# A change to a kernel

A Trainium2 kernel in Tile. Each change is traced through the code before it is run; then its result is given, and at the end why.

## The inputs

From the reference program:

~~~python
D_MODEL = 1024
BATCH = 1
SEQ = 256
DEPTH = 2
N_A = DEPTH // 2
N_B = DEPTH - N_A
N_HEADS = 8
HEAD_DIM = D_MODEL // (2 * N_HEADS)
V_DIM = 2 * HEAD_DIM
CONV_WIDTH = 3
N_GROUPS = 4
EXPERTS_PER_GROUP = 4
N_EXPERTS = N_GROUPS * EXPERTS_PER_GROUP
TOP_K = 2
D_EXPERT = D_MODEL // 2
Q_BLOCK = 128
EPS = 1e-6
NEG_INF = -1e30
kernel_name = "yoco_shortconv_diffattn_hmoe_adaln"
_drawn_inputs = setup_inputs
def setup_inputs(seed: int = 0) -> dict:
    key = jax.random.key(seed)
    ks = iter(jax.random.split(key, 40))
    D = D_MODEL
    f32 = jnp.float32
    def nrm(shape, s):
        return jax.random.normal(next(ks), shape, f32) * s
    return {
        "x": nrm((BATCH, SEQ, D), 1.0),
        "c": nrm((BATCH, D), 1.0),
        "mod_w": nrm((DEPTH, D, 6 * D), 0.5 * D ** -0.5),
        "mod_b": nrm((DEPTH, 6 * D), 0.02),
        "norm_mix_g": 1.0 + nrm((DEPTH, D), 0.02),
        "norm_ffn_g": 1.0 + nrm((DEPTH, D), 0.02),
        "conv_in_w": nrm((N_A, D, 3 * D), D ** -0.5),
        "conv_w": nrm((N_A, CONV_WIDTH, D), CONV_WIDTH ** -0.5),
        "conv_b": nrm((N_A, D), 0.02),
        "conv_out_w": nrm((N_A, D, D), D ** -0.5),
        "kv_mod_w": nrm((D, 2 * D), 0.5 * D ** -0.5),
        "kv_mod_b": nrm((2 * D,), 0.02),
        "kv_norm_g": 1.0 + nrm((D,), 0.02),
        "kv_w": nrm((D, 2 * D), D ** -0.5),
        "q_w": nrm((N_B, D, D), D ** -0.5),
        "lam_q1": nrm((N_B, HEAD_DIM), 0.1),
        "lam_k1": nrm((N_B, HEAD_DIM), 0.1),
        "lam_q2": nrm((N_B, HEAD_DIM), 0.1),
        "lam_k2": nrm((N_B, HEAD_DIM), 0.1),
        "subln_g": 1.0 + nrm((N_B, V_DIM), 0.02),
        "o_w": nrm((N_B, D, D), D ** -0.5),
        "router_group_w": nrm((DEPTH, D, N_GROUPS), D ** -0.5),
        "router_group_b": nrm((DEPTH, N_GROUPS), 0.01),
        "router_exp_w": nrm((DEPTH, D, N_EXPERTS), D ** -0.5),
        "router_exp_b": nrm((DEPTH, N_EXPERTS), 0.01),
        "exp_w1": nrm((DEPTH, N_EXPERTS, D, D_EXPERT), D ** -0.5),
        "exp_w3": nrm((DEPTH, N_EXPERTS, D, D_EXPERT), D ** -0.5),
        "exp_w2": nrm((DEPTH, N_EXPERTS, D_EXPERT, D), D_EXPERT ** -0.5),
        "final_norm_g": 1.0 + nrm((D,), 0.02),
    }
def setup_inputs(seed=0):
    import zlib
    import numpy as np
    out = dict(_drawn_inputs(seed))
    spreads = {}
    factors = {'norm_mix_g': 3.212,
     'norm_ffn_g': 3.769,
     'conv_b': 6.073,
     'kv_mod_b': 5.704,
     'kv_norm_g': 8.0,
     'lam_q1': 4.506,
     'lam_k1': 5.762,
     'lam_q2': 4.751,
     'lam_k2': 8.0,
     'subln_g': 7.807,
     'router_group_b': 6.49,
     'router_exp_b': 7.587,
     'final_norm_g': 2.743}
    for name, (base, spread) in spreads.items():
        noise = np.random.default_rng([zlib.crc32(name.encode()), seed]).standard_normal(out[name].shape)
        drawn = base * np.exp(spread * noise) if base else spread * noise
        out[name] = __import__('jax').numpy.asarray(drawn.astype(out[name].dtype))
    for name, factor in factors.items():
        out[name] = (out[name] * factor).astype(out[name].dtype)
    return out
~~~

## The kernel

This version passes the check below. Parts that the changes do not touch are left out, as marked.

~~~python
import math
from contextlib import ExitStack
import concourse.bass as bass
import concourse.tile as tile
from concourse import mybir
from concourse._compat import with_exitstack
from concourse.masks import make_identity
F32 = mybir.dt.float32
FR = mybir.dt.float32r
BF16 = mybir.dt.bfloat16
I32 = mybir.dt.int32
ALU = mybir.AluOpType
AF = mybir.ActivationFunctionType
AX = mybir.AxisListType
PSUM = bass.MemoryType.PSUM
D = 1024
S = 256
K = 8
NH = 8
NE = 16
CAP = 64
EPS = 1e-6
LAMBDA_INIT = 0.8 - 0.6 * math.exp(-0.3)
NW = 15
NT = 11
LA = 3
OV = 3, 6
@with_exitstack
def tile_yoco_trunk(ctx: ExitStack, tc: tile.TileContext,
                    x, c, mod_w, mod_b, norm_mix_g, norm_ffn_g, conv_in_w, conv_w, conv_b,
                    conv_out_w, kv_mod_w, kv_mod_b, kv_norm_g, kv_w, q_w, lam_q1, lam_k1,
                    lam_q2, lam_k2, subln_g, o_w, router_group_w, router_group_b,
                    router_exp_w, router_exp_b, exp_w1, exp_w3, exp_w2, final_norm_g, out):
    nc = tc.nc
    PE, V, A, G = nc.tensor, nc.vector, nc.scalar, nc.gpsimd
    const = ctx.enter_context(tc.tile_pool(name="const", bufs=1))
    wp = ctx.enter_context(tc.tile_pool(name="wp", bufs=NW))
    bigp = ctx.enter_context(tc.tile_pool(name="bigp", bufs=4))
    rowp = ctx.enter_context(tc.tile_pool(name="rowp", bufs=2))
    p2k = ctx.enter_context(tc.tile_pool(name="p2k", bufs=NT))
    p1 = ctx.enter_context(tc.tile_pool(name="p1", bufs=1))
    sm = ctx.enter_context(tc.tile_pool(name="sm", bufs=1))
    acc = ctx.enter_context(tc.tile_pool(name="acc", bufs=8, space=PSUM))
    ctx.enter_context(tc.manual_schedule())
    def ps(name):
        return acc.tile([128, 512], F32, name=name, tag="acc")
    def hi_part(hi, a):
        A.activation(hi, a, AF.Copy)
    def lo_part(eng, lo, a, hi):
        eng.tensor_tensor(lo, a, hi.bitcast(F32), op=ALU.subtract)
    def t2k(name, dt=F32, n=512):
        return p2k.tile([128, n], dt, name=name, tag="t2k")
    def pk(w):
        return w.rearrange("(p k) f -> p k f", p=128)
    def kp(w):
        return w.rearrange("(k p) f -> p k f", p=128)
    def half(h):
        return slice(512 * h, 512 * h + 512)
    stream = []
    def add(*ks, n=2):
        for i in range(n):
            for key, src in ks:
                m = src.shape[1] // n
                stream.append((key, i * m, src[:, i * m:i * m + m]))
    def mod_chunk(l, v, h):
        add((("mod", l, v, h), pk(mod_w[l][:, half(2 * v + h)])))
    def pair(l, n, last=False):
        es = (2 * n, 2 * n + 1)
        add(*((("w1", l, e), pk(exp_w1[l, e])) for e in es))
        add(*((("w3", l, e), pk(exp_w3[l, e])) for e in es), n=4 if last else 2)
        if last:
            for h in range(2):
                add(*((("w2", l, e, h), pk(exp_w2[l, e])[:, :, half(h)]) for e in es), n=2 + 2 * h)
        else:
            add(*((("w2", l, e), pk(exp_w2[l, e])) for e in es))
    for v in range(2):
        for h in range(2):
            mod_chunk(0, v, h)
    CIN = [(blk, j) for j in range(2) for blk in "cvb"]
# ... lines 80 to 91 left out
    for h in range(4):
        add((("kv", h), pk(kv_w[:, half(h)])))
        if h < 2:
            mod_chunk(1, 0, h)
            if h == 1:
                mod_chunk(1, 1, 0)
        else:
            mod_chunk(1, (1, 2)[h - 2], (1, 0)[h - 2])
    for h, vs in enumerate((((2, 1),), ((3, 0), (3, 1)))):
# ... lines 101 to 110 left out
    where, size, tiles = {}, {}, {}
    for i, (key, k0, src) in enumerate(stream):
        where[key, k0] = i
        size[key] = src.shape[1]
    nxt = [0]
    part = [None, 2048]
    def upto(n):
        while nxt[0] < min(n, len(stream)):
            key, k0, src = stream[nxt[0]]
            kn, fn = src.shape[1:]
            if kn * fn < 2048:
                if part[1] == 2048:
                    part[:] = [wp.tile([128, 2048], F32, name="w"), 0]
                w = part[0][:, part[1]:part[1] + kn * fn].rearrange("p (n f) -> p n f", n=kn)
                part[1] += kn * fn
            else:
                w = wp.tile([128, kn, fn], F32, name="w")
            nc.sync.dma_start(w, src)
            tiles[key, k0] = w
            nxt[0] += 1
    def W(key, k, n=1):
        k0 = k - k % size[key]
        upto(where[key, k0] + 1)
        w = tiles[key, k0]
        return w[:, k - k0, :] if n == 1 else w[:, k - k0:k - k0 + n, :]
    prepared, order = {}, []
    def prepare(n):
        while len(prepared) < min(n, len(order)):
            kk = order[len(prepared)]
            w = W(*kk)
            hi, lo = t2k("whi", FR), t2k("wlo", FR)
            hi_part(hi, w)
            lo_part(V if kk[1] % 4 == 1 and kk[0] not in (("q", 1), ("o", 0), ("o", 1)) else G, lo, w, hi)
            prepared[kk] = hi, lo
    def parts(key, k):
        prepare(order.index((key, k)) + LA)
        return prepared[key, k]
    class Proj:
        def __init__(self, key, xh, xl, across, name):
            self.key, self.xh, self.xl, self.across = key, xh, xl, across
            self.p = [ps(name), ps(name)]
            if across:
                for p in self.p:
                    PE.matmul(p, lhsT=zero.to_broadcast([128, 128]), rhs=zero.to_broadcast([128, 512]),
                              start=True, stop=False)
        def step(self, k, tts=(0, 1)):
            wh, wl = parts(self.key, k)
            xh, xl = self.xh(k), self.xl(k)
            for i, (w, x) in enumerate(((wh, xh), (wh, xl), (wl, xh))):
                first, last = k + i == 0, k + i == K + 1
                if self.across:
                    for b in range(4):
                        PE.matmul(self.p[b // 2][:, 256 * (b % 2):256 * (b % 2) + 256],
                                  lhsT=w[:, 128 * b:128 * b + 128], rhs=x,
                                  start=False, stop=last and b % 2 == 1)
                else:
                    for tt in tts:
                        PE.matmul(self.p[tt], lhsT=x[:, 128 * tt:128 * tt + 128], rhs=w,
                                  start=first, stop=last)
    xs = const.tile([128, 2, D], F32, name="xs")
    for tt in range(2):
        nc.sync.dma_start(xs[:, tt], x[0, 128 * tt:128 * tt + 128, :])
    R = const.tile([42, 512], F32, name="R")
# ... lines 174 to 185 left out
    ident = const.tile([128, 128], F32, name="ident")
    make_identity(nc, ident)
    neghalf = const.tile([128, 16], F32, name="neghalf")
    G.memset(neghalf, -0.5)
    sel4 = const.tile([128, 1], F32, name="sel4")
# ... lines 191 to 193 left out
    zero = const.tile([128, 1], BF16, name="zero")
    G.memset(zero, 0.0)
    ones = const.tile([128, 128], F32, name="ones")
    G.memset(ones, 1.0)
    iot = const.tile([128, 128], F32, name="iot")
    G.iota(iot, pattern=[[1, 128]], base=0, channel_multiplier=0,
           allow_small_or_imprecise_dtypes=True)
    tri = const.tile([128, 128], F32, name="tri")
# ... lines 202 to 204 left out
    low4 = const.tile([128, 4, 4], F32, name="low4")
# ... lines 206 to 208 left out
    tmp = wp.tile([128, 2048], F32, name="w")
# ... lines 210 to 217 left out
    rb = const.tile([128, 2, 20], F32, name="rb")
# ... lines 219 to 230 left out
    Rc = const.tile([128, K, 21], F32, name="Rc")
    V.tensor_copy(Rc, pcol[:, 0:21 * K].rearrange("p (k v) -> p k v", k=K))
    cact = const.tile([128, K], F32, name="cact")
    A.activation(cact, Rc[:, :, 20], AF.Silu)
    def gemv_pe(key):
        p = ps("pg")
        for i in range(2):
            for j in range(4):
                PE.matmul(p[32 * j:32 * j + 32], lhsT=cact[:, 4 * i + j:4 * i + j + 1].to_broadcast([128, 32]), rhs=W(key, 4 * i + j),
                          start=i == 0, stop=i == 1)
        g = t2k("gsb")
        A.activation(g, p, AF.Copy)
        return g, sel4
    def gemv_v(key):
        g = t2k("gsb")
        def op(k):
            if k == 0:
                V.tensor_scalar(g, W(key, 0), cact[:, 0:1], None, op0=ALU.mult)
            else:
                V.scalar_tensor_tensor(g, W(key, k), cact[:, k:k + 1], g, op0=ALU.mult, op1=ALU.add)
        def add_bias(r):
            V.scalar_tensor_tensor(g[0:42], R, ident[0:42, r:r + 1], g[0:42], op0=ALU.mult, op1=ALU.add)
        return g, ones[:, 0:1], op, add_bias
    waiting, running, ready = [], [], []
    def step(n):
        for _ in range(n):
# ... lines 257 to 271 left out
    def finish(age=0):
        while ready and ready[0][1] >= age:
            ready.pop(0)[0].finish()
    def tick(n):
        step(n)
        for t in ready:
            t[1] += 1
        finish(3)
    class Cols:
        def __init__(self, keys):
            self.keys, self.pc = list(keys), None
            self.part = []
        def next_key(self):
            return self.keys[len(self.part)]
        def finish(self):
            if self.pc is None:
                self.pc = sm.tile([128, K], F32, name="pcs", bufs=4)
                self.h = 0
            g, s = self.part[self.h]
            p = ps("pc")
            rng = slice(64 * self.h, 64 * self.h + 64)
            for k in range(K):
                PE.matmul(p[rng, k:k + 1], lhsT=g[:, k::8], rhs=s, start=True, stop=True)
            V.tensor_copy(self.pc[rng], p[rng, 0:K])
            self.h += 1
    class Row:
        def __init__(self, l, v):
            self.l, self.v = l, v
            self.row = rowp.tile([128, D], F32, name="row")
            self.part, self.h = [], 0
        def next_key(self):
            return "mod", self.l, self.v, len(self.part)
        def bias(self, h):
            return 12 * self.l + 2 * self.v + h
        def finish(self):
            g, s = self.part[self.h]
            p = ps("pr")
            if s is sel4:
                row_bias(p, self.bias(self.h), start=True, stop=False)
            PE.matmul(p, lhsT=s.to_broadcast([128, 128]), rhs=g, start=s is not sel4, stop=True)
            A.activation(self.row[:, half(self.h)], p, AF.Copy)
            self.h += 1
    def pe_start(task):
        task.part.append(gemv_pe(task.next_key()))
    def at_once(task):
        pe_start(task)
        task.finish()
    def mod_cols(l, v):
        return Cols([("mod", l, v, h) for h in range(2)])
    def shift_scale(prefix, csh, csc, v, gidx):
        sh = const.tile([128, K], F32, name=prefix + "sh")
        V.tensor_add(sh, csh.pc, Rc[:, :, v])
        gsc = const.tile([128, K], F32, name=prefix + "gs")
        V.scalar_tensor_tensor(gsc, csc.pc, 1.0, Rc[:, :, v + 1], op0=ALU.add, op1=ALU.add)
        V.tensor_mul(gsc, gsc, Rc[:, :, gidx])
        return sh, gsc
    def row_bias(p, r, **kw):
        PE.matmul(p, lhsT=ident[0:42, r:r + 1].to_broadcast([42, 128]), rhs=R, **kw)
    class Norm:
        def __init__(self):
            self.ss = sm.tile([128, 2, 2], F32, name="ss", bufs=2)
        def square(self, tt, h):
            A.activation(t2k("sq"), xs[:, tt, half(h)], AF.Square, accum_out=self.ss[:, tt, h:h + 1])
        def rstd(self):
            ms = sm.tile([128, 2], F32, name="ms", bufs=2)
            V.tensor_add(ms, self.ss[:, :, 0], self.ss[:, :, 1])
            V.tensor_scalar(ms, ms, 1.0 / D, EPS, op0=ALU.mult, op1=ALU.add)
            rstd = sm.tile([128, 2], F32, name="rstd", bufs=2)
            G.tensor_tensor(rstd, ms, neghalf[:, 0:2], op=ALU.pow)
            return rstd
        def apply(self):
            rstd = self.rstd()
            xn = bigp.tile([128, 2, D], F32, name="xn", tag="big")
            V.tensor_scalar(xn[:, 0], xs[:, 0], rstd[:, 0:1], None, op0=ALU.mult)
            A.activation(xn[:, 1], xs[:, 1], AF.Copy, scale=rstd[:, 1:2])
            return xn
    def transposed(xn, k2):
        p = ps("ph")
        for kk in range(2):
            for tt in range(2):
                PE.transpose(p[:, 256 * kk + 128 * tt:256 * kk + 128 * tt + 128],
                             xn[:, tt, 2 * k2 + kk::8], ident)
        return p
    def pairs(p):
        return p.rearrange("p (k t) -> p k t", k=2)
    def modulate(h, mod, k, on_v, src=None):
        sh, gsc = mod
        src = h if src is None else src
        if on_v:
            V.tensor_scalar(h, src, gsc[:, k:k + 1], sh[:, k:k + 1], op0=ALU.mult, op1=ALU.add)
        else:
            A.activation(h, src, AF.Identity, scale=gsc[:, k:k + 1], bias=sh[:, k:k + 1])
    def split(xh, xl, x, eng):
        hi_part(xh, x)
        lo_part(eng, xl, x, xh)
    def route(l, hT, fill):
        lp = ps("lp")
        for i in range(2):
            for j in range(4):
                PE.matmul(lp[32 * j:32 * j + 32, 0:S], lhsT=rw[:, l, 4 * i + j, :],
                          rhs=hT[:, 4 * i + j, :], start=i == 0, stop=i == 1)
        lq = p2k.tile([128, S], F32, name="lq", tag="t2k")
        V.tensor_copy(lq, lp[:, 0:S])
        lt = ps("lt")
        for tt in range(2):
            PE.transpose(lt[:, 128 * tt:128 * tt + 128], lq[:, 128 * tt:128 * tt + 128], ident)
        fill()
        lg = sm.tile([128, 2, 20], F32, name="lg")
        V.tensor_reduce(lg, lt[:, 0:S].rearrange("p (t j n) -> p t n j", t=2, j=4)[:, :, 0:20],
                        axis=AX.X, op=ALU.add)
        V.tensor_add(lg, lg, rb[:, None, l, :].to_broadcast([128, 2, 20]))
        r4 = lg.rearrange("p t (g e) -> p (t g) e", e=4)
        b4 = [128, 10, 4, 4]
        mine, other = r4[:, :, :, None].to_broadcast(b4), r4[:, :, None, :].to_broadcast(b4)
        ahead = p1.tile(b4, F32, name="ahead", tag="ohc", bufs=4)
        tie = p1.tile(b4, F32, name="tie", tag="ohc", bufs=4)
        V.tensor_tensor(ahead, other, mine, op=ALU.is_gt)
        V.tensor_tensor(tie, other, mine, op=ALU.is_equal)
        V.tensor_mul(tie, tie, low4[:, None, :, :].to_broadcast(b4))
        V.tensor_add(ahead, ahead, tie)
        rank = sm.tile([128, 2, 20], F32, name="rank")
        V.tensor_reduce(rank.rearrange("p t (g e) -> p (t g) e", e=4), ahead, axis=AX.X, op=ALU.add)
        ohg = sm.tile([128, 2, 4], F32, name="ohg")
        V.tensor_scalar(ohg, rank[:, :, 0:4], 1.0, None, op0=ALU.is_lt)
        sel = sm.tile([128, 3, NE], F32, name="sel")
        for t in range(2):
            V.scalar_tensor_tensor(sel[:, t].rearrange("p (g e) -> p g e", g=4),
                                   rank[:, t, 4:20].rearrange("p (g e) -> p g e", g=4), 2.0,
                                   ohg[:, t, :, None].to_broadcast([128, 4, 4]),
                                   op0=ALU.is_lt, op1=ALU.mult)
        pp = ps("pp")
        PE.matmul(pp[:, 0:32], lhsT=tri, rhs=sel[:, 0:2].rearrange("p t e -> p (t e)"),
                  start=True, stop=False)
        PE.matmul(pp[:, 16:32], lhsT=ones, rhs=sel[:, 0], start=False, stop=True)
        fill()
        m5 = sm.tile([128, 10, 1], F32, name="m5")
        V.tensor_reduce(m5, r4, axis=AX.X, op=ALU.max)
        ex = sm.tile([128, 2, 20], F32, name="ex")
        e4 = ex.rearrange("p t (g e) -> p (t g) e", e=4)
        V.tensor_sub(e4, r4, m5.to_broadcast([128, 10, 4]))
        A.activation(ex, ex, AF.Exp)
        if l == 0:
            A.activation(lsum, lsum, AF.Exp)
        posm = sm.tile([128, 2, NE], F32, name="posm")
        V.scalar_tensor_tensor(posm.rearrange("p t e -> p (t e)"), pp[:, 0:32], 1.0,
                               sel[:, 0:2].rearrange("p t e -> p (t e)"), op0=ALU.add, op1=ALU.mult)
        V.tensor_scalar(posm, posm, -1.0, None, op0=ALU.add)
        G.tensor_tensor(sel[:, 2], sel[:, 0], sel[:, 1], op=ALU.add)
        def weights():
            V.scalar_tensor_tensor(ex[:, :, 4:20], rank[:, :, 4:20], 2.0, ex[:, :, 4:20],
                                   op0=ALU.is_lt, op1=ALU.mult)
            den = sm.tile([128, 2, 5], F32, name="den")
            V.tensor_reduce(den.rearrange("p t g -> p (t g)"), e4, axis=AX.X, op=ALU.add)
            V.reciprocal(den, den)
            V.tensor_mul(ohg, ohg, den[:, :, 1:5])
            V.tensor_mul(ohg, ohg, den[:, :, 0:1].to_broadcast([128, 2, 4]))
            comb = sm.tile([128, 2, NE], F32, name="comb")
            c4 = [128, 2, 4, 4]
            V.tensor_mul(comb.rearrange("p t (g e) -> p t g e", g=4),
                         ex[:, :, 4:20].rearrange("p t (g e) -> p t g e", g=4),
                         ohg[:, :, :, None].to_broadcast(c4))
            return comb
        return posm, weights, sel[:, 2]
    def most(tot):
        pp = ps("pp")
        PE.matmul(pp[:, 0:16], lhsT=ones, rhs=tot, start=True, stop=True)
        cnt = sm.tile([128, 1], F32, name="cnt")
        V.tensor_reduce(cnt, pp[:, 0:16], axis=AX.X, op=ALU.max)
        cnti = sm.tile([128, 1], I32, name="cnti")
        V.tensor_copy(cnti, cnt)
        return cnti
    class Gather:
        def __init__(self, m, xhl, posm, comb, mod):
            self.m, self.xhl, self.comb, self.mod = m, xhl, comb, mod
            self.oh = p1.tile([128, 2, 4, CAP], FR, name="ohe")
            for tt in range(2):
                V.tensor_tensor(self.oh[:, tt], iot[:, None, 0:CAP].to_broadcast([128, 4, CAP]),
                                posm[:, tt, 4 * m:4 * m + 4][:, :, None].to_broadcast([128, 4, CAP]),
                                op=ALU.is_equal)
            self.xg = bigp.tile([128, K, 4 * CAP], F32, name="xg", tag="big")
        def part(self, k4):
            for k2 in range(2 * k4, 2 * k4 + 2):
                p = ps("pgx")
                for kk in range(2):
                    k, i = 2 * k2 + kk, 0
                    for tt in range(2):
                        for x in self.xhl:
                            PE.matmul(p[:, 256 * kk:256 * kk + 256], lhsT=x[:, tt, k::8],
                                      rhs=self.oh[:, tt].rearrange("p e s -> p (e s)"),
                                      start=i == 0, stop=i == 3)
                            i += 1
                for kk in range(2):
                    k = 2 * k2 + kk
                    modulate(self.xg[:, k], self.mod, k, kk == 0, p[:, 256 * kk:256 * kk + 256])
        def back(self):
            oh = self.oh.bitcast(F32)
            self.st = p2k.tile([128, 2, S], FR, name="sct", tag="t2k")
            self.cs = sm.tile([128, 2], F32, name="cs", bufs=2)
            p, pc = ps("psc"), ps("pcs")
            for i in range(2):
                o = [oh[:, tt, 2 * i:2 * i + 2].rearrange("p e s -> p (e s)") for tt in range(2)]
                for tt in range(2):
                    PE.transpose(p[:, 256 * i + 128 * tt:256 * i + 128 * tt + 128], o[tt], ident)
                e = 4 * self.m + 2 * i
                for tt in range(2):
                    PE.matmul(pc[:, 2 * i:2 * i + 2], lhsT=o[tt], rhs=self.comb[0][:, tt, e:e + 2],
                              start=tt == 0, stop=tt == 1)
            A.activation(self.st, p.rearrange("p (i t) -> p i t", i=2), AF.Copy)
            for i in range(2):
                r = slice(64 * i, 64 * i + 64)
                A.activation(self.cs[r], pc[r, i:4:2], AF.Copy)
    def moe_up(l, n, xg, nm, mid=None):
        es = (2 * n, 2 * n + 1)
        p = ps("p" + nm)
        for k in range(K):
            for i in range(2):
                c = 64 * (2 * (n % 2) + i)
                PE.matmul(p[64 * i:64 * i + 64], lhsT=xg[:, k, c:c + 64],
                          rhs=W((nm, l, es[i]), k), start=k == 0, stop=k == K - 1)
            if k == 3 and mid is not None:
                mid()
        return p
    def moe_hid(pw1, pw3):
        s = t2k("silu")
        A.activation(s, pw1, AF.Silu)
        V.tensor_mul(s, s, pw3)
        return s
    def moe_hid_T(hid):
        p = ps("pht")
        for k in range(4):
            PE.transpose(p[:, 128 * k:128 * k + 128], hid[:, k::4], ident)
        hT = p2k.tile([128, 4, 128], F32, name="hidT", tag="t2k")
        A.activation(hT, p.rearrange("p (k s) -> p k s", k=4), AF.Copy)
        return hT
    def moe_down(l, n, hT, cs, row, st):
        es = (2 * n, 2 * n + 1)
        ys = []
        py = [ps("py") for _ in range(2)]
        last = l == 1 and n == 7
        for h, k in [(h, k) for h in range(2) for k in range(4)]:
            for i in range(2):
                w = W(("w2", l, es[i], h), k) if last else W(("w2", l, es[i]), k)[:, half(h)]
                PE.matmul(py[h][64 * i:64 * i + 64], lhsT=hT[:, k, 64 * i:64 * i + 64],
                          rhs=w, start=k == 0, stop=k == 3)
            if last and (h, k) == (1, 1):
                moe_scatter(ys, st, then1, (0,))
            if k == 3:
                y = t2k("y")
                V.scalar_tensor_tensor(y, py[h], cs[:, n % 2:n % 2 + 1], row[:, half(h)],
                                       op0=ALU.mult, op1=ALU.mult)
                if n == 7:
                    ys.append((y,))
                else:
                    ys.append((t2k("yh", FR), t2k("yl", FR)))
                    split(*ys[h], y, G)
        return ys, st
    def moe_scatter(ys, st, then=None, hs=(0, 1)):
        for h in hs:
            for tt in range(2):
                p = ps("psx")
                sel = st[:, 128 * tt:128 * tt + 128]
                if len(ys[h]) == 1:
                    PE.matmul(p, lhsT=sel.bitcast(F32), rhs=ys[h][0], start=True, stop=True)
                else:
                    for i, v in enumerate(ys[h]):
                        PE.matmul(p, lhsT=sel, rhs=v, start=i == 0, stop=i == 1)
                V.tensor_add(xs[:, tt, half(h)], xs[:, tt, half(h)], p)
                if then is not None:
                    then(tt, h)
    def moe_overflow(l, xhl, posm, comb, cnti, sh, gsc, row):
        v = nc.values_load(cnti[0:1, 0:1], min_val=0, max_val=S)
        with tc.If(v > CAP):
            with tc.For_i(0, NE, 1) as ei:
                pc = sm.tile([128, 2, 1], F32, name="ovp")
                cc = sm.tile([128, 2, 1], F32, name="ovc")
                V.tensor_copy(pc, posm[:, :, bass.ds(ei, 1)])
                V.tensor_copy(cc, comb[:, :, bass.ds(ei, 1)])
                pb = sm.tile([128, 2, 1], F32, name="ovb")
                oh = p1.tile([128, 2, 128], FR, name="ovo", tag="ohe")
                sc = p1.tile([128, 2, 128], F32, name="ovs", tag="ohc", bufs=4)
                xg = wp.tile([128, K, 128], F32, name="w")
                st = p2k.tile([128, S], F32, name="ovst", tag="t2k")
                wt = wp.tile([128, 2 * D], F32, name="w")
                wt2 = wp.tile([128, D], F32, name="w")
                shd = p2k.tile([128, 2, 128], F32, name="ovsl", tag="t2k")
                s, hd = shd[:, 0], shd[:, 1]
                y = t2k("ovy0"), t2k("ovy1")
                for b in range(2):
                    lo = CAP + 128 * b
                    V.tensor_scalar(pb, pc, float(-lo), None, op0=ALU.add)
                    for tt in range(2):
                        V.tensor_scalar(oh[:, tt], iot[:, 0:128], pb[:, tt], None, op0=ALU.is_equal)
                        V.tensor_scalar(sc[:, tt], oh[:, tt].bitcast(F32), cc[:, tt], None, op0=ALU.mult)
                    for k4 in range(2):
                        p = ps("ovg")
                        for kk in range(4):
                            for i, a in enumerate(xhl):
                                for tt in range(2):
                                    PE.matmul(p[:, 128 * kk:128 * kk + 128],
                                              lhsT=a[:, tt, 4 * k4 + kk::8], rhs=oh[:, tt],
                                              start=i + tt == 0, stop=i + tt == 2)
                        for kk in range(4):
                            k = 4 * k4 + kk
                            V.tensor_scalar(xg[:, k], p[:, 128 * kk:128 * kk + 128],
                                            gsc[:, k:k + 1], sh[:, k:k + 1],
                                            op0=ALU.mult, op1=ALU.add)
                    p = ps("ovt")
                    for tt in range(2):
                        PE.transpose(p[:, 128 * tt:128 * tt + 128], sc[:, tt], ident)
                    V.tensor_copy(st, p[:, 0:S])
                    py = [ps("ovy"), ps("ovy")]
                    for fb in range(4):
                        fs = slice(128 * fb, 128 * fb + 128)
                        w1 = wt[:, 0:D].rearrange("p (k f) -> p k f", k=K)
                        w3 = wt[:, D:2 * D].rearrange("p (k f) -> p k f", k=K)
                        w2 = wt2
                        nc.sync.dma_start(w1, exp_w1[l, bass.ds(ei, 1), :, fs].rearrange(
                            "e (p k) f -> p (e k) f", p=128))
                        nc.sync.dma_start(w3, exp_w3[l, bass.ds(ei, 1), :, fs].rearrange(
                            "e (p k) f -> p (e k) f", p=128))
                        nc.sync.dma_start(w2, exp_w2[l, bass.ds(ei, 1), fs, :].rearrange(
                            "e p f -> p (e f)"))
                        p = ps("ovh")
                        for j, w in enumerate((w1, w3)):
                            for k in range(K):
                                PE.matmul(p[:, 128 * j:128 * j + 128], lhsT=w[:, k, :],
                                          rhs=xg[:, k, :], start=k == 0, stop=k == K - 1)
                        A.activation(s, p[:, 0:128], AF.Silu)
                        V.tensor_mul(hd, s, p[:, 128:256])
                        for h in range(2):
                            PE.matmul(py[h], lhsT=hd, rhs=w2[:, half(h)],
                                      start=fb == 0, stop=fb == 3)
                    for h in range(2):
                        V.tensor_mul(y[h], py[h], row[:, half(h)])
                    for h in range(2):
                        for tt in range(2):
                            p = ps("ovsx")
                            PE.matmul(p, lhsT=st[:, 128 * tt:128 * tt + 128], rhs=y[h],
                                      start=True, stop=True)
                            V.tensor_add(xs[:, tt, half(h)], xs[:, tt, half(h)], p)
    def moe(l, norm, sh, gsc, row, fill, then):
        xn = norm.apply()
        fill()
        hT = bigp.tile([128, K, S], F32, name="hT", tag="big")
        for k2 in range(K // 2):
            p = transposed(xn, k2)
            for kk in range(2):
                modulate(hT[:, 2 * k2 + kk], (sh, gsc), 2 * k2 + kk, kk == 0, p[:, 256 * kk:256 * kk + 256])
        xhl = [bigp.tile([128, 2, D], FR, name=n, tag="big") for n in ("xh", "xl")]
        for h in range(2):
            split(*(v[:, :, half(h)] for v in xhl), xn[:, :, half(h)], G)
        posm, comb, tot = route(l, hT, fill)
        comb = [comb]
        gs = {}
        def gather(n, stage):
            if n > 6:
                return
            if stage == 0:
                gs[n] = gs[n + 1] = Gather(n // 2, xhl, posm, comb, (sh, gsc))
            gs[n].part(stage)
        def rest():
            gather(0, 1)
            comb[0] = comb[0]()
        gather(0, 0)
        late = None
        for n in range(8):
            last = l == 1 and n == 7
            if last:
                upto(len(stream))
            g = gs[n]
            pw1 = moe_up(l, n, g.xg, "w1", rest if n == 0 else None)
            if n in (5, 6):
                fill()
            if last and late is not None:
                moe_scatter(*late)
            pw3 = moe_up(l, n, g.xg, "w3")
            hid = moe_hid(pw1, pw3)
            if late is not None and not last:
                moe_scatter(*late)
            if n == 0:
                fill()
                g.back()
            hT = moe_hid_T(hid)
            gather(n - n % 2 + 2, n % 2)
            late = moe_down(l, n, hT, g.cs, row, g.st[:, n % 2])
            if n % 2 and n < 7:
                gs[n + 1].back()
            if n == max(0, OV[l] - 2):
                cnti = most(tot)
            if l == 0 and n == 7:
                prepare(len(prepared) + 3)
            if n == OV[l]:
                moe_scatter(*late)
                late = None
                upto(len(stream) if l else where[("w1", l, 2 * n + 2), 0] + NW - 3)
                moe_overflow(l, xhl, posm, comb[0], cnti, sh, gsc, row)
        moe_scatter(*late, then, (1,) if l == 1 else (0, 1))
    norm = Norm()
    for tt in range(2):
        for h in range(2):
            norm.square(tt, h)
    xn = norm.apply()
    hT = bigp.tile([128, K, S], F32, name="hT", tag="big")
    for k2 in range(K // 2):
        A.activation(hT[:, 2 * k2:2 * k2 + 2], pairs(transposed(xn, k2)), AF.Copy)
    csh, csc = mod_cols(0, 0), mod_cols(0, 1)
    for t in (csh, csc):
        for _ in range(2):
            at_once(t)
    order.extend((("cin", *c), k) for c in CIN for k in range(K))
    order.extend((("cout", h), k) for h in range(2) for k in range(K))
    prepare(2)
    amod = shift_scale("a0", csh, csc, 0, 14)
    hTh, hTl = (bigp.tile([128, K, S], FR, name=n, tag="big") for n in ("hTh", "hTl"))
    for k in range(0, K + 2, 2):
        if k < K:
            for kk in (k, k + 1):
                modulate(hT[:, kk], amod, kk, True)
            hi_part(hTh[:, k:k + 2], hT[:, k:k + 2])
        if k > 0:
            lo_part(V, hTl[:, k - 2:k], hT[:, k - 2:k], hTh[:, k - 2:k])
    rw = const.tile([128, 2, K, 32], F32, name="rw")
    G.memset(rw, 0.0)
# ... lines 695 to 697 left out
    lsum = const.tile([128, 2], F32, name="lsum")
    V.tensor_mul(lamv[:, 0:4:2], lamv[:, 0:4:2], lamv[:, 1:4:2])
    V.tensor_reduce(lsum, lamv[:, 0:4:2], axis=AX.X, op=ALU.add)
    pcv = ps("pcv")
    PE.transpose(pcv[:, 0:33], C33, ident[0:33, 0:33])
    cw = const.tile([128, 33], F32, name="cw")
# ... lines 704 to 706 left out
    waiting.extend(t for t in (rowa, csh, csc) for _ in range(2))
    yT = bigp.tile([128, K, S], F32, name="yT", tag="big")
    yTh, yTl = hTh, hTl
    for i, (blk, j) in enumerate(CIN):
        if blk == "c":
            czs = bigp.tile([128, 2, 4, S], F32, name="czs", tag="big")
            cs, zs = czs[:, 0], czs[:, 1]
        pr = Proj(("cin", blk, j), lambda k: hTh[:, k], lambda k: hTl[:, k], True, "pci")
        for k in range(K):
# ... lines 716 to 719 left out
        for b2 in range(2):
            pv = pr.p[b2].rearrange("p (b t) -> p b t", b=2)
            bs = slice(2 * b2, 2 * b2 + 2)
            if blk == "c":
                A.activation(cs[:, bs], pv, AF.Copy)
            elif blk == "v":
                V.tensor_mul(zs[:, bs], pv, cs[:, bs])
                for b in (2 * b2, 2 * b2 + 1):
                    ch = 4 * j + b
                    zc = cs[:, b]
                    V.tensor_scalar(zc, zs[:, b], cw[:, 16 + ch:17 + ch],
                                    cw[:, 24 + ch:25 + ch], op0=ALU.mult, op1=ALU.add)
                    for d in (1, 2):
                        t = 2 - d
                        V.scalar_tensor_tensor(zc[:, d:S], zs[:, b, 0:S - d], cw[:, 8 * t + ch:8 * t + ch + 1],
                                               zc[:, d:S], op0=ALU.mult, op1=ALU.add)
            else:
                V.tensor_mul(yT[:, 4 * j + 2 * b2:4 * j + 2 * b2 + 2], pv, cs[:, bs])
    for k in (4, 6):
        split(yTh[:, k:k + 2], yTl[:, k:k + 2], yT[:, k:k + 2], V)
    def residual(p, row, norm, tt, h):
        t = t2k("t")
        V.tensor_mul(t, p, row.row[:, half(h)])
        (V if h else G).tensor_tensor(xs[:, tt, half(h)], xs[:, tt, half(h)], t, op=ALU.add)
        norm.square(tt, h)
    step(100)
    finish()
    sh, gsc = shift_scale("f0", csh, csc, 3, 16)
    rowf = Row(0, 5)
    waiting.append(rowf)
# ... lines 750 to 755 left out
        for tt in range(2):
# ... lines 757 to 763 left out
    def fill0():
        if fl:
            fl.pop(0)()
# ... lines 767 to 770 left out
    order.extend((("o", h), k) for h in range(2) for k in range(6, 8))
    moe(0, norm, sh, gsc, rowf.row, fill0, normB.square)
    xn = normB.apply()
    hh, hl = (bigp.tile([128, K, S], FR, name=n, tag="big") for n in ("hh", "hl"))
    qh = wp.tile([128, K, S], F32, name="w")
    ph = [transposed(xn, k2) for k2 in range(K // 2)]
    kvh = []
    for k2 in range(K // 2 + 1):
        if k2 < K // 2:
            kvh.append(pairs(t2k("kvh")))
            for kk in range(2):
                modulate(kvh[k2][:, kk], kvmod, 2 * k2 + kk, True, ph[k2][:, 256 * kk:256 * kk + 256])
            hi_part(hh[:, 2 * k2:2 * k2 + 2], kvh[k2])
        if k2 > 0:
            ks = slice(2 * k2 - 2, 2 * k2)
            lo_part(V, hl[:, ks], kvh[k2 - 1], hh[:, ks])
    kT = bigp.tile([128, NH, S], F32, name="kT", tag="big")
    vv = bigp.tile([128, 2, D], F32, name="vv", tag="big")
    scratch = wp.tile([128, 2048], F32, name="w")
# ... lines 790 to 799 left out
    waiting.extend(t for t in (csh, csc, rowa, fsh) for _ in range(2))
    for j in range(4):
        pr = Proj(("kv", j), lambda k: hh[:, k], lambda k: hl[:, k], j < 2, "pkv")
        for k in range(K):
            pr.step(k)
            tick(1 + k % 2 if j < 3 else 1)
            if j == 0 and k < K // 2:
                A.activation(qh[:, 2 * k:2 * k + 2], pairs(ph[k]), AF.Copy)
            if (j, k) == (3, 0):
                while len(csc.part) < 2:
                    step(1)
                finish()
                qmod = shift_scale("a1", csh, csc, 6, 15)
                for kk in range(K):
                    modulate(qh[:, kk], qmod, kk, kk % 3 != 2)
            if j == 3:
# ... lines 816 to 827 left out
    nlam = sm.tile([128, 1], F32, name="nlam")
    V.scalar_tensor_tensor(nlam, lsum[:, 1:2], -LAMBDA_INIT, lsum[:, 0:1], op0=ALU.add, op1=ALU.subtract)
    subc = sm.tile([128, 1], F32, name="subc")
    V.tensor_scalar(subc, cw[:, 32:33], 1.0 - LAMBDA_INIT, None, op0=ALU.mult)
    qT = wp.tile([128, NH, S], F32, name="w")
# ... lines 833 to 835 left out
    def q_chunk(j):
        return Proj(("q", j), lambda k: hh[:, k], lambda k: hl[:, k], True, "pq")
    def q_done(j, pr):
        for u in range(2):
            h = 4 * j + 2 * u
            A.activation(qT[:, h:h + 2], pr.p[u].rearrange("p (b t) -> p b t", b=2), AF.Copy)
    biases = {}
    def head_bias(h):
        biases[h] = p1.tile([128, S], F32, name="bias", tag="ohc", bufs=4)
        G.tensor_scalar(biases[h], dist, 2.0 ** (-8.0 * (h + 1) / NH), None, op0=ALU.mult)
    def scores(h):
        scs[h] = ps("psc0"), ps("psc1")
        for qb in (1, 0):
            for i, p in enumerate(scs[h]):
                PE.matmul(p[:, cols[qb]], lhsT=qT[64 * i:64 * i + 64, h, 128 * qb:128 * qb + 128],
                          rhs=kT[64 * i:64 * i + 64, h, 0:128 * (qb + 1)], start=True, stop=True)
    def biased(h):
        pr = prb[:, h % 2]
        st = sts[h] = sm.tile([128, 4, 4], F32, name="sms", bufs=4)
        for qb in (1, 0):
            for i, p in enumerate(scs[h]):
                V.tensor_tensor_reduce(pr[:, i, cols[qb]], p[:, cols[qb]], biases[h][:, S - 128 * (qb + 1):S],
                                       scale=0.125, scalar=-3.0e38, op0=ALU.add, op1=ALU.max,
                                       accum_out=st[:, 0, 2 * qb + i:2 * qb + i + 1])
        V.tensor_scalar(st[:, 1], st[:, 0], -1.0, None, op0=ALU.mult)
    def exps(h):
        pr, st = prb[:, h % 2], sts[h]
        for qb in (1, 0):
            for i in range(2):
                c = 2 * qb + i
                A.activation(pr[:, i, cols[qb]], pr[:, i, cols[qb]], AF.Exp, bias=st[:, 1, c:c + 1],
                             accum_out=st[:, 2, c:c + 1])
    def combine(h):
        pr, st = prb[:, h % 2], sts[h]
        V.reciprocal(st[:, 3], st[:, 2])
        V.scalar_tensor_tensor(st[:, 1, 0:2], st[:, 3, 1:4:2], nlam, st[:, 2, 0:4:2], op0=ALU.mult, op1=ALU.mult)
        for qb in (1, 0):
            V.scalar_tensor_tensor(pr[:, 0, cols[qb]], pr[:, 1, cols[qb]], st[:, 1, qb:qb + 1],
                                   pr[:, 0, cols[qb]], op0=ALU.mult, op1=ALU.add)
    def probs_T(h):
        p = ps("paT")
        for b in range(3):
            PE.transpose(p[:, 128 * b:128 * b + 128], prb[:, h % 2, 0, 128 * b:128 * b + 128], ident)
        aT = p2k.tile([128, 3, 128], F32, name="aT", tag="t2k")
        A.activation(aT, p[:, 0:384].rearrange("p (b q) -> p b q", b=3), AF.Copy)
        aTs[h] = aT
    def attend(h):
        aT = aTs[h]
        po = pos[h] = ps("poo")
        hs = slice(128 * h, 128 * h + 128)
        PE.matmul(po[:, 0:128], lhsT=aT[:, 2], rhs=vv[:, 0, hs], start=True, stop=True)
        PE.matmul(po[:, 128:256], lhsT=aT[:, 0], rhs=vv[:, 0, hs], start=True, stop=False)
        PE.matmul(po[:, 128:256], lhsT=aT[:, 1], rhs=vv[:, 1, hs], start=False, stop=True)
        o = ons[h] = p1.tile([128, 2, 128], F32, name="on", tag="ohc", bufs=4)
        for t in range(2):
            A.activation(o[:, t], po[:, 128 * t:128 * t + 128], AF.Square,
                         scale=sts[h][:, 3, 2 * t:2 * t + 1], accum_out=sts[h][:, 0, t:t + 1])
    def head_rstd(h):
        st = sts[h]
        V.tensor_scalar(st[:, 0, 0:2], st[:, 0, 0:2], 1.0 / 128, EPS, op0=ALU.mult, op1=ALU.add)
        G.tensor_tensor(st[:, 1, 2:4], st[:, 0, 0:2], neghalf[:, 0:2], op=ALU.pow)
        G.tensor_tensor(st[:, 0, 2:4], st[:, 1, 2:4], st[:, 3, 0:4:2], op=ALU.mult)
    def head_norm(h):
        for t in range(2):
            A.activation(ons[h][:, t], pos[h][:, 128 * t:128 * t + 128], AF.Copy,
                         scale=sts[h][:, 0, 2 + t:3 + t])
    def head_T(h):
        p = ps("pot")
        for t in range(2):
            PE.transpose(p[:, 128 * t:128 * t + 128], ons[h][:, t], ident)
        V.tensor_scalar(oT[:, h], p[:, 0:S], subc, None, op0=ALU.mult)
    def head_hi(h):
        hi_part(oTh[:, h], oT[:, h])
    def head_lo(h):
        lo_part(V, oTl[:, h], oT[:, h], oTh[:, h])
    def when(f, h):
        if 0 <= h < NH:
            f(h)
# ... lines 914 to 956 left out
    sh, gsc = shift_scale("f1", fsh, fsc, 9, 17)
    for h in range(2):
        for tt in range(2):
# ... lines 960 to 963 left out
    frow = rowp.tile([128, D], F32, name="row")
    def final_row(h):
        p = ps("pf")
        row_bias(p, 38 + h, start=True, stop=True)
        A.activation(frow[:, half(h)], p, AF.Copy)
    fl1 = [lambda: (pe_start(rowf), pe_start(rowf)), rowf.finish, lambda: None, rowf.finish,
           lambda: final_row(0), lambda: final_row(1)]
    def fill1():
        if fl1:
            fl1.pop(0)()
    ss = sm.tile([128, 2, 2], F32, name="ss", bufs=2)
    ms = sm.tile([128, 2], F32, name="ms", bufs=2)
    def then1(tt, h):
# ... lines 977 to 982 left out
        rstd = sm.tile([128, 2], F32, name="rstd", bufs=2)
# ... lines 984 to 988 left out
        o = bigp.tile([128, 2, D], F32, name="xo", tag="big")
# ... lines 990 to 996 left out
_INS = ['x', 'c', 'mod_w', 'mod_b', 'norm_mix_g', 'norm_ffn_g', 'conv_in_w', 'conv_w', 'conv_b',
# ... lines 998 to 1000 left out
_OUTS = [((1, 256, 1024), 'float32')]
def kernel(**inputs):
# ... lines 1003 to 1009 left out
    for name in _INS:
        a = _np.ascontiguousarray(inputs[name])
        arrays[f"in_{name}_dram"] = a
        args.append(nc.dram_tensor(f"in_{name}_dram", a.shape, _mybir.dt.from_np(a.dtype),
                                   kind="ExternalInput").ap())
    for i, (shape, dtype) in enumerate(_OUTS):
        args.append(nc.dram_tensor(f"out_{i}_dram", shape, _mybir.dt.from_np(_np.dtype(dtype)),
# ... lines 1017 to 1022 left out
~~~

## The check

Each version is built for the chip and then run in the instruction-level simulator with its race detector on. The run must end, and the outputs must be finite and agree with the reference within bounds. A version can fail by a data race, a semaphore race, a deadlock, NaN or inf, wrong values, a read of memory that it has not written, or a refusal by the build. The simulator fills memory that was never written with NaN and refuses most reads of bytes that still belong to an earlier tile. Tile gives a tile its slot at its first write; tiles of one tag take their slots in the order in which the code first writes them, while other ready work may be reordered; a deadlock over slots is found when the kernel is built. The race detector takes semaphore waits and drains, with what follows from them, as order. Queue order serves between TensorE's matmuls and transposes, except in the row-tile case below; on another engine it does not order a compute instruction's write after an earlier compute instruction's read, whatever the distance. It also counts as data races, when nothing orders them, two engines on one PSUM bank and 32-partition quadrant, reads included; two matmuls from different row tiles of one tiling mode into one bank and quadrant; and two Pool instructions in which different Q7 cores both read or both write the same 16 partitions, the cores being counted from each operand's start partition. A wait on an engine's compute instruction covers its earlier compute instructions. Most reads of SBUF or PSUM bytes last written under another tensor's name are refused, padding included.

## Change 1, to the kernel above

~~~diff
--- before.py
+++ after.py
@@ -21,7 +21,7 @@
 CAP = 64
 EPS = 1e-6
 LAMBDA_INIT = 0.8 - 0.6 * math.exp(-0.3)
-NW = 15
+NW = 14
 NT = 11
 LA = 3
 OV = 3, 6
@@ -35,7 +35,7 @@
     PE, V, A, G = nc.tensor, nc.vector, nc.scalar, nc.gpsimd
     const = ctx.enter_context(tc.tile_pool(name="const", bufs=1))
     wp = ctx.enter_context(tc.tile_pool(name="wp", bufs=NW))
-    bigp = ctx.enter_context(tc.tile_pool(name="bigp", bufs=4))
+    bigp = ctx.enter_context(tc.tile_pool(name="bigp", bufs=5))
     rowp = ctx.enter_context(tc.tile_pool(name="rowp", bufs=2))
     p2k = ctx.enter_context(tc.tile_pool(name="p2k", bufs=NT))
     p1 = ctx.enter_context(tc.tile_pool(name="p1", bufs=1))
@@ -443,43 +443,40 @@
     class Gather:
         def __init__(self, m, xhl, posm, comb, mod):
             self.m, self.xhl, self.comb, self.mod = m, xhl, comb, mod
-            self.oh = p1.tile([128, 2, 4, CAP], FR, name="ohe")
+            self.oh = p1.tile([128, 2, 8, CAP], FR, name="ohe")
             for tt in range(2):
-                V.tensor_tensor(self.oh[:, tt], iot[:, None, 0:CAP].to_broadcast([128, 4, CAP]),
-                                posm[:, tt, 4 * m:4 * m + 4][:, :, None].to_broadcast([128, 4, CAP]),
+                V.tensor_tensor(self.oh[:, tt], iot[:, None, 0:CAP].to_broadcast([128, 8, CAP]),
+                                posm[:, tt, 8 * m:8 * m + 8][:, :, None].to_broadcast([128, 8, CAP]),
                                 op=ALU.is_equal)
-            self.xg = bigp.tile([128, K, 4 * CAP], F32, name="xg", tag="big")
-        def part(self, k4):
-            for k2 in range(2 * k4, 2 * k4 + 2):
-                p = ps("pgx")
-                for kk in range(2):
-                    k, i = 2 * k2 + kk, 0
-                    for tt in range(2):
-                        for x in self.xhl:
-                            PE.matmul(p[:, 256 * kk:256 * kk + 256], lhsT=x[:, tt, k::8],
-                                      rhs=self.oh[:, tt].rearrange("p e s -> p (e s)"),
-                                      start=i == 0, stop=i == 3)
-                            i += 1
-                for kk in range(2):
-                    k = 2 * k2 + kk
-                    modulate(self.xg[:, k], self.mod, k, kk == 0, p[:, 256 * kk:256 * kk + 256])
-        def back(self):
+            self.xg = [bigp.tile([128, K, 4 * CAP], F32, name="xg", tag="big") for _ in range(2)]
+        def part(self, k0, n):
+            for k in range(k0, k0 + n):
+                p, i = ps("pgx"), 0
+                for tt in range(2):
+                    for x in self.xhl:
+                        PE.matmul(p, lhsT=x[:, tt, k::8], rhs=self.oh[:, tt].rearrange("p e s -> p (e s)"),
+                                  start=i == 0, stop=i == 3)
+                        i += 1
+                for q in range(2):
+                    modulate(self.xg[q][:, k], self.mod, k, q == 0, p[:, 256 * q:256 * q + 256])
+        def back(self, q):
             oh = self.oh.bitcast(F32)
-            self.st = p2k.tile([128, 2, S], FR, name="sct", tag="t2k")
-            self.cs = sm.tile([128, 2], F32, name="cs", bufs=2)
+            st = p2k.tile([128, 2, S], FR, name="sct", tag="t2k")
+            cs = sm.tile([128, 2], F32, name="cs", bufs=2)
             p, pc = ps("psc"), ps("pcs")
             for i in range(2):
-                o = [oh[:, tt, 2 * i:2 * i + 2].rearrange("p e s -> p (e s)") for tt in range(2)]
+                o = [oh[:, tt, 4 * q + 2 * i:4 * q + 2 * i + 2].rearrange("p e s -> p (e s)") for tt in range(2)]
                 for tt in range(2):
                     PE.transpose(p[:, 256 * i + 128 * tt:256 * i + 128 * tt + 128], o[tt], ident)
-                e = 4 * self.m + 2 * i
+                e = 8 * self.m + 4 * q + 2 * i
                 for tt in range(2):
                     PE.matmul(pc[:, 2 * i:2 * i + 2], lhsT=o[tt], rhs=self.comb[0][:, tt, e:e + 2],
                               start=tt == 0, stop=tt == 1)
-            A.activation(self.st, p.rearrange("p (i t) -> p i t", i=2), AF.Copy)
+            A.activation(st, p.rearrange("p (i t) -> p i t", i=2), AF.Copy)
             for i in range(2):
                 r = slice(64 * i, 64 * i + 64)
-                A.activation(self.cs[r], pc[r, i:4:2], AF.Copy)
+                A.activation(cs[r], pc[r, i:4:2], AF.Copy)
+            return st, cs
     def moe_up(l, n, xg, nm, mid=None):
         es = (2 * n, 2 * n + 1)
         p = ps("p" + nm)
@@ -547,12 +544,12 @@
                 V.tensor_copy(pc, posm[:, :, bass.ds(ei, 1)])
                 V.tensor_copy(cc, comb[:, :, bass.ds(ei, 1)])
                 pb = sm.tile([128, 2, 1], F32, name="ovb")
-                oh = p1.tile([128, 2, 128], FR, name="ovo", tag="ohe")
+                oh = p1.tile([128, 2, 128], FR, name="ovo", tag="ohc", bufs=4)
                 sc = p1.tile([128, 2, 128], F32, name="ovs", tag="ohc", bufs=4)
-                xg = wp.tile([128, K, 128], F32, name="w")
+                xw = wp.tile([128, 2 * D], F32, name="w")
+                xg, wt2 = xw[:, 0:D].rearrange("p (k s) -> p k s", k=K), xw[:, D:2 * D]
                 st = p2k.tile([128, S], F32, name="ovst", tag="t2k")
                 wt = wp.tile([128, 2 * D], F32, name="w")
-                wt2 = wp.tile([128, D], F32, name="w")
                 shd = p2k.tile([128, 2, 128], F32, name="ovsl", tag="t2k")
                 s, hd = shd[:, 0], shd[:, 1]
                 y = t2k("ovy0"), t2k("ovy1")
@@ -623,39 +620,38 @@
         posm, comb, tot = route(l, hT, fill)
         comb = [comb]
         gs = {}
-        def gather(n, stage):
-            if n > 6:
-                return
-            if stage == 0:
-                gs[n] = gs[n + 1] = Gather(n // 2, xhl, posm, comb, (sh, gsc))
-            gs[n].part(stage)
+        def gather(m, k0, n):
+            if k0 == 0:
+                gs[m] = Gather(m, xhl, posm, comb, (sh, gsc))
+            gs[m].part(k0, n)
         def rest():
-            gather(0, 1)
+            gather(0, 4, 4)
             comb[0] = comb[0]()
-        gather(0, 0)
+        gather(0, 0, 4)
         late = None
         for n in range(8):
             last = l == 1 and n == 7
             if last:
                 upto(len(stream))
-            g = gs[n]
-            pw1 = moe_up(l, n, g.xg, "w1", rest if n == 0 else None)
+            g, q = gs[n // 4], n // 2 % 2
+            pw1 = moe_up(l, n, g.xg[q], "w1", rest if n == 0 else None)
             if n in (5, 6):
                 fill()
             if last and late is not None:
                 moe_scatter(*late)
-            pw3 = moe_up(l, n, g.xg, "w3")
+            pw3 = moe_up(l, n, g.xg[q], "w3")
             hid = moe_hid(pw1, pw3)
             if late is not None and not last:
                 moe_scatter(*late)
             if n == 0:
                 fill()
-                g.back()
+                st, cs = g.back(0)
             hT = moe_hid_T(hid)
-            gather(n - n % 2 + 2, n % 2)
-            late = moe_down(l, n, hT, g.cs, row, g.st[:, n % 2])
+            if n in (2, 3):
+                gather(1, 4 * (n - 2), 4)
+            late = moe_down(l, n, hT, cs, row, st[:, n % 2])
             if n % 2 and n < 7:
-                gs[n + 1].back()
+                st, cs = gs[(n + 1) // 4].back((n + 1) // 2 % 2)
             if n == max(0, OV[l] - 2):
                 cnti = most(tot)
             if l == 0 and n == 7:
~~~

### Trace

1. Hunks in order.
- `NW` 15 to 14: tag `w` has one slot fewer; the lookahead `NW - 3` becomes 11.
- `bigp` bufs 4 to 5: tag `big`.
- `Gather.__init__`: `ohe` becomes [128,2,8,64]; `xg` becomes two `big` tiles; `posm` index `8*m`.
- `part(k0, n)`: one PSUM bank per k, 512 columns, and two `modulate` calls.
- `back(q)`: offsets `4*q`; returns `st, cs`.
- `moe_overflow`: `oh` moves to tag `ohc`; `xg` and `wt2` share one `w` tile `xw`.
- `moe`: two Gathers per layer; `gather(1, ...)` is called at n = 2 and n = 3.

2. SBUF per partition. A `w` slot is 2048×4 = 8192 B and a `big` slot is 2×1024×4 = 8192 B, so −8192 + 8192 = 0. `ohe` grows from 2×4×64×4 = 2048 to 4096 B. `ovo` is 1024 B, and `ohc` tiles such as `bias` ([128,256] F32) are already 1024 B. Net growth is +2048 B. The visible total before the change: wp 122880, bigp 32768, rowp 8192, p2k 22528, `xs` 8192, `R` 2048, `rw` 2048, four 512 B constants 2048, `Rc` 672, `ohc` 4096, `ohe` 2048, which gives 207520 B. After the change it is 209568 B, against about 208 KiB = 212992 B (the Trainium skill, "SBUF — State Buffer"). About 3.3 KiB remain for `sm` and the smaller constants. The `sm` tiles visible are each under 200 B. Some allocations are left out, so the total cannot be closed; a refusal for space is possible but not shown.

3. Operands in `part`. The matmul output is `p`, 512 fp32, one bank. `rhs` is 8×64 = 512 columns of FR and `lhsT` is FR. Flags are start at i=0 and stop at i=3. The two `modulate` calls read one bank from VectorE (q=0) and ScalarE (q=1); both read the single tile `p`, and Tile serialises a same-bank pair of engines within one tile, so no bank collision follows. Columns 256q..256q+255 hold experts 8m+4q..8m+4q+3. At n=2, q=1 and c=0 selects expert 4 = 2n. At n=7, m=1, q=1 and c=128,192 select experts 14 and 15. The indices agree.

4. `back`. n=0 calls `back(0)`, covering experts 0–3. After n=1, `gs[0].back(1)` gives e=4,6. After n=3, `gs[1].back(0)` gives e=8,10. After n=5, `gs[1].back(1)` gives e=12,14. `late` captures `st[:, n % 2]` before `st` is reassigned. `gs[0].back(1)` is traced at n=1, before `Gather(1)` writes the single `ohe` slot at n=2, so that slot is released in time.

5. Tag `big`, five slots, in order of first write within `moe`:
- `xn` takes slot 1, `hT` slot 2, `xh` slot 3 and `xl` slot 4.
- `xn` is released after the transposes and `split`; `hT` after the router matmuls in `route`.
- `xh` and `xl` stay live through every `part` and through `moe_overflow`.
- `gather(0,0,4)` writes `xg0[0]` (fifth) and `xg0[1]` (a slot freed by `xn`).
- Live tiles are `xh`, `xl`, `xg0[0]`, `xg0[1]`, with one slot free.

6. Second gather. `xg0[0]` is last read at n=1 by `moe_up(l, 1, g.xg[0], "w3")`, after which two slots are free. At n=2, `gather(1, 0, 4)` writes `xg1[0]` and `xg1[1]` at k=0. Live tiles are `xh`, `xl`, `xg0[1]`, `xg1[0]`, `xg1[1]`, which is five. `xg0[1]` is read until n=3, but nothing requests a sixth slot before then. Can an earlier-phase tile still hold a slot? In layer 0, `hT`, `hTh`, `hTl`, `yT` and `czs` are last read in the conv phase. In layer 1, `hh`, `hl`, `kT` and `vv` serve attention. The old code ran the same phases with four slots, and entered `moe` needing `xn`, `hT`, `xh`, `xl` live together during `split`. All four slots were therefore free of older tiles. Five now suffice.

7. Coverage of `xg1`. n=2 writes k=0..3 and n=3 writes `gather(1, 4, 4)`, k=4..7, without rebuilding since k0≠0. The first read is at n=4. For `xg0`, `rest` runs after k==3 and writes k=4..7 before `moe_up` reads k=4. Every k is written before use.

8. Overflow placement. For l=0, OV=3: `gs[1].back(0)` has run and `back(1)` comes at n=5, after the `If`. `gs[1].oh` is therefore live across the block, and `ovo` no longer asks for `ohe`, which avoids a cycle on a one-slot tag. In `ohc`, `oh` and `sc` need 2 of 4 slots; `ahead` and `tie` were released in `route`. `oh` is written by `V.tensor_scalar(oh[:, tt], ...)` under its own name before it is read.

9. Tag `w` at the `If`. Layer 0: `upto(where[("w1",0,8),0] + 11)` loads 11 entries from pair 4, each 4×512 or 2×1024 = 2048 elements, one slot each. The block needs `xw` and `wt`: 11 + 2 = 13 of 14. The old count was 12 + 3 = 15 of 15, so one slot is now spare. Layer 1, OV=6: `upto(len(stream))` loads the last pair:
- `w1`: 4 tiles.
- `w3` with n=4: 8 pieces of 1024, 4 tiles.
- `w2` h=0 with n=2: 4 pieces of 1024, 2 tiles.
- `w2` h=1 with n=4: 8 pieces of 512, 2 tiles.
That is 12 + 2 = 14 of 14, matching the old 12 + 3 = 15. It fits exactly, provided `qh`, `qT` and `scratch` are released, which the old exact fit also required.

10. Is 14 enough elsewhere? A pair normally holds up to 12 tiles, loaded on demand by `W`. In attention, at most two of `qh`, `scratch` and `qT` hold slots at once, leaving 12 for `kv`, `q`, `o` and mod chunks of two tiles each, loaded in stream order. A mod chunk passed by `upto` stays live until `step` consumes it. The consuming lines of `step` and the stream order are left out, so the peak cannot be counted; this stays open.

11. `xw` aliasing. VectorE writes `xg` in columns 0..1023 and the DMA writes `w2` into 1024..2047; the ranges are disjoint and within one tile, and Tile tracks the accesses. `w2` is reloaded per fb after the `py[h]` matmuls read it, a write-after-read on the tracked tile. `xg[:, k]` is written for k=0..7 before `ovh` reads it.

12. PSUM and `t2k`. `part` now takes four banks per call instead of two. Each is released after its two `modulate` reads. In `rest` only `pw1` is held open, whose first matmul precedes them, so the other 7 banks rotate freely. `t2k` usage is unchanged.

13. Weighing. Indices, coverage and the printed slot counts all close. The open risks are refusal for SBUF space (+2048 B near the limit) and a slot deadlock on `w` in the left-out attention section. The riskiest new access is the write of `xg1[1]` at n=2, which needs the fifth `big` slot; it is closed by `bufs=5` together with the last read of `xg0[0]` in `moe_up` at n=1. The forecast is a pass.

Verdict before the run: it passes the check (chance of passing: 62 in 100).

### Result

The version passed the check. It also gave the right result on a Trainium2 chip.

## Why change 1 passed

A near version deadlocked:

~~~text
DeadlockException: Deadlock detected!
Tile w_6029 (needed by I-6009, BassTileConditionalBlock from kernel.py::540) is waiting for a slot of tag 'w' (without tag= or offset=, a tile's tag is its name) of pool 'wp' (bufs=14); only 12 of that tag's slots are held (by w_5959, w_5961, w_5963, w_5965, w_5967, w_5970, w_5973, w_5976, w_5979, w_5982, w_5985, w_5990), but this control-flow block can't start until as many are free as its body uses.
If the tiles on a line above must be live at the same time, raise bufs= for their tag or give some of them another tag.
  line 1014, in kernel: with _tile.TileContext(nc) as tc:
~~~

From that version to this one:

~~~diff
--- before.py
+++ after.py
@@ -547,8 +547,8 @@
                 oh = p1.tile([128, 2, 128], FR, name="ovo", tag="ohc", bufs=4)
                 sc = p1.tile([128, 2, 128], F32, name="ovs", tag="ohc", bufs=4)
-                xg = wp.tile([128, K, 128], F32, name="w")
+                xw = wp.tile([128, 2 * D], F32, name="w")
+                xg, wt2 = xw[:, 0:D].rearrange("p (k s) -> p k s", k=K), xw[:, D:2 * D]
                 st = p2k.tile([128, S], F32, name="ovst", tag="t2k")
                 wt = wp.tile([128, 2 * D], F32, name="w")
-                wt2 = wp.tile([128, D], F32, name="w")
                 shd = p2k.tile([128, 2, 128], F32, name="ovsl", tag="t2k")
                 s, hd = shd[:, 0], shd[:, 1]
~~~

The tightest place is tag `w` at `tc.If(v > CAP)` in layer 1. The deciding rule comes from the message, for a body that uses no more of a tag's tiles than `bufs`: a control-flow block cannot start until as many of that tag's slots are free as its body uses, tiles already held across it not counted.

At n == OV[1] = 6, `upto(len(stream))` loads the whole last pair: 4 `w1` tiles, 4 shared tiles for `w3` (8 pieces of 1024), and 2 + 2 for the `w2` halves, 12 in all. Their readers come at n = 7, after the block, so none is released before it. With `NW = 14`, two slots are free.

`xw = wp.tile([128, 2 * D], F32, name="w")` packs `xg` and `wt2` into one tile, so the body needs only `xw` and `wt`: 12 + 2 = 14.

The near version kept `xg`, `wt` and `wt2` apart: 12 + 3 = 15 against `bufs=14`. Its message lists 12 holders, w_5959 to w_5990. It names no layer; layer 1 is likely, since layer 0 holds 11 and 11 + 3 = 14 fits. Tile found that deadlock while building, so no program reached a chip. In the original kernel the same three lines were protected by `NW = 15`.

The other one-slot risk, `ohe` held across the layer 0 block until `back(1)`, is closed by `tag="ohc"` on `ovo` (the opposite not run).

The trace in hindsight. The forecast was right. Step 9 decided it: 12 + 2 = 14 of 14 in layer 1, and the message's 12 holders match that count. Its layer 0 figures, 13 of 14 against the old 15 of 15, also recount.

Steps 2 and 10 stayed open on left-out lines (allocations, `step`, stream order). The proviso in step 9 on `qh`, `qT` and `scratch`, and the attention-phase lifetimes in step 6, also rested on them. The build's pass settles SBUF space and the `w` peak in attention. Step 13 named `xg1[1]` as the riskiest access; the near version broke at step 9's exact fit instead.

To carry over. When a change lowers `bufs` of a tag that a `tc.If` body also allocates from, and the body uses no more of that tag's tiles than `bufs`, count at each such block the tiles held across it plus the other tiles its body uses, against the new `bufs`. Do it per call site, since a prefetch to the end of the stream does not shrink with the constant.
